# A change to a kernel

A Trainium2 kernel in Tile for eight cores. Each change is traced through the code before it is run; then its result is given, and at the end why.

## The inputs

From the reference program:

~~~python
D_MODEL = 1024
BATCH = 1
SEQ = 256
DEPTH = 2
D_MIX = D_MODEL
HG_HEADS = 4
HG_DK = 128
HG_DV = 128
HG_W = HG_HEADS * HG_DV
HG_CHUNK = 64
NSA_HEADS = 8
NSA_KV_HEADS = 2
NSA_DH = 64
NSA_G = NSA_HEADS // NSA_KV_HEADS
NSA_W = NSA_HEADS * NSA_DH
KV_W = NSA_KV_HEADS * NSA_DH
CMP_BLOCK = 32
CMP_STRIDE = 16
CMP_HIDDEN = 128
SLC_BLOCK = 64
SLC_TOPK = 16
SLC_Q_BLOCK = 64
WINDOW = 512
Q_BLOCK = 128
FORCE_SCORE = 1e4
ROPE_THETA = 500000.0
ROPE_DIM = NSA_DH // 4
PLE_DIM = 256
RMS_EPS = 1e-6
IN_SPLITS = (HG_W,) * 5 + (NSA_W,) + (KV_W,) * 6 + (3 * NSA_HEADS, NSA_W)
IN_COLS = 5 * HG_W + NSA_W + 6 * KV_W + 3 * NSA_HEADS + NSA_W
kernel_name = "hymba_hgrn2_nsa_trunk"
_drawn_inputs = setup_float32
def setup_float32(seed: int = 0) -> dict:
    key = jax.random.key(0)
    ks = jax.random.split(key, 16)
    n = jax.random.normal
    f32 = jnp.float32
    return {
        "x": n(ks[0], (BATCH, SEQ, D_MODEL), f32),
        "p": n(ks[1], (DEPTH, BATCH, SEQ, PLE_DIM), f32),
        "norm_g": 1.0 + 0.05 * n(ks[2], (DEPTH, D_MODEL), f32),
        "w_in": n(ks[3], (DEPTH, D_MODEL, IN_COLS), f32) * D_MODEL ** -0.5,
        "hgrn_lb": 0.5 * n(ks[4], (DEPTH, HG_HEADS * HG_DK), f32),
        "hgrn_onorm_g": 1.0 + 0.05 * n(ks[5], (DEPTH, HG_DV), f32),
        "nsa_qnorm_g": 1.0 + 0.05 * n(ks[6], (DEPTH, NSA_DH), f32),
        "nsa_knorm_g": 1.0 + 0.05 * n(ks[7], (DEPTH, 3, NSA_DH), f32),
        "cmp_pe": 0.1 * n(ks[8], (DEPTH, 2, CMP_BLOCK, NSA_DH), f32),
        "cmp_w1": n(ks[9], (DEPTH, 2, CMP_BLOCK * NSA_DH, CMP_HIDDEN), f32) * (CMP_BLOCK * NSA_DH) ** -0.5,
        "cmp_w2": n(ks[10], (DEPTH, 2, CMP_HIDDEN, NSA_DH), f32) * CMP_HIDDEN ** -0.5,
        "w_out": n(ks[11], (DEPTH, D_MIX, D_MODEL), f32) * (0.5 * D_MIX ** -0.5),
        "ple_norm_g": 1.0 + 0.05 * n(ks[12], (DEPTH, D_MODEL), f32),
        "w_pg": n(ks[13], (DEPTH, D_MODEL, D_MODEL), f32) * D_MODEL ** -0.5,
        "w_pp": n(ks[14], (DEPTH, PLE_DIM, D_MODEL), f32) * (0.5 * PLE_DIM ** -0.5),
    }
def setup_float32(seed=0):
    import zlib
    import numpy as np
    out = dict(_drawn_inputs(seed))
    spreads = {}
    factors = {'norm_g': 3.066,
     'hgrn_onorm_g': 7.117,
     'nsa_qnorm_g': 8.0,
     'nsa_knorm_g': 8.0,
     'cmp_pe': 7.868,
     'ple_norm_g': 24.582}
    for name, (base, spread) in spreads.items():
        noise = np.random.default_rng([zlib.crc32(name.encode()), seed]).standard_normal(out[name].shape)
        drawn = base * np.exp(spread * noise) if base else spread * noise
        out[name] = __import__('jax').numpy.asarray(drawn.astype(out[name].dtype))
    for name, factor in factors.items():
        out[name] = (out[name] * factor).astype(out[name].dtype)
    return out
def setup_inputs():
    return {k: jnp.asarray(v).astype(jnp.bfloat16) for k, v in setup_float32(0).items()}
~~~

## The kernel

This version passes the check below. Parts that the changes do not touch are left out, as marked.

~~~python
import numpy as np
import concourse.bass as bass
from concourse import mybir
F32, BF, F16 = mybir.dt.float32, mybir.dt.bfloat16, mybir.dt.float16
AF = mybir.ActivationFunctionType
OP = mybir.AluOpType
AX = mybir.AxisListType
EPS = 1e-6
G8 = [list(range(8))]
ALL = ("core_a", "core_b", "hbm")
LEV = (1, 2, 4, 8, 16, 32)
def input_shard_spec():
    return {"p": (None, None, ALL, None)}
def bc(ap, axis, n):
    a = ap.unsqueeze(axis)
    s = list(a.shape)
    s[axis] = n
    return a.to_broadcast(s)
def custom(ap, off, dims):
    return bass.AP(tensor=ap.tensor, offset=ap.offset + off, ap=[list(ap.ap[0])] + [list(d) for d in dims])
def tables():
    i = np.arange(128)
# ... lines 23 to 45 left out
    C = np.concatenate([co, co], 1).reshape(2, 128, 16).transpose(1, 0, 2)
    S = np.concatenate([-si, si], 1).reshape(2, 128, 16).transpose(1, 0, 2)
# ... lines 48 to 50 left out
def kernel(tc, ins, outs):
    nc = tc.nc
    V, A, P, T, SP = nc.vector, nc.scalar, nc.gpsimd, nc.tensor, nc.sync
    b16, h16, f32 = tables()
    tb = nc.inline_tensor(b16, name="tab_b")
    th = nc.inline_tensor(h16, name="tab_h")
    tf = nc.inline_tensor(f32, name="tab_f")
    with tc.sbuf_pool(name="sb", bufs=1) as sb, tc.psum_pool(name="ps", bufs=1) as ps, tc.manual_schedule():
        cnt = [0]
        def S(shape, dt=F32, tag=None):
            cnt[0] += 1
            return sb.tile(list(shape), dt, name=f"s{cnt[0]}", tag=tag or f"s{cnt[0]}")
        def B(i, shape=(128, 512), dt=F32):
            cnt[0] += 1
            return ps.tile(list(shape), dt, name=f"p{cnt[0]}", tag=f"b{i}")
        def mm(out, l, r, st=True, sp=True, tp=None):
            kw = {} if tp is None else {"tile_position": tp}
            return T.matmul(out, lhsT=l, rhs=r, start=st, stop=sp, skip_group_check=True, **kw)
        xs = S([128, 2, 1024], BF)
        X = ins["x"][0].rearrange("(t p) d -> p t d", p=128)
        SP.dma_start(out=xs[:, 0, :], in_=X[:, 0, :])
        A.dma_start(out=xs[:, 1, :], in_=X[:, 1, :])
        ch = S([128, 768], F16)
        A.dma_start(out=ch[:, 0:256], in_=th[:, 0:256])
        idh, nidh, m0 = ch[:, 0:128], ch[:, 128:256], ch[:, 256:384]
        masks = ch[:, 384:768].rearrange("p (l t) -> p l t", l=6)
# ... lines 77 to 85 left out
        P.dma_start(out=rows[0:16, :], in_=ins["norm_g"][:, :].rearrange("l (k p) -> (l k) p", p=128))
        P.dma_start(out=rows[16:32, :], in_=ins["ple_norm_g"][:, :].rearrange("l (k p) -> (l k) p", p=128))
        P.dma_start(out=rows[32:34, :], in_=ins["hgrn_onorm_g"][:, :])
        gq = S([128, 2, 64], BF)
        P.dma_start(out=gq[:], in_=ins["nsa_qnorm_g"][:, :].unsqueeze(0).to_broadcast([128, 2, 64]))
        gk = S([128, 2, 192], BF)
        P.dma_start(out=gk[:], in_=ins["nsa_knorm_g"][:, :, :].rearrange("l b d -> l (b d)").unsqueeze(0).to_broadcast([128, 2, 192]))
        pidr = nc.partition_id()
        pid = pidr
        pe_s = S([128, 64], BF)
        P.dma_start(out=pe_s[:], in_=ins["cmp_pe"][:, :, :, :].rearrange("l k t d -> (l k t) d"))
        cw2 = S([128, 4, 64], BF)
        P.dma_start(out=cw2[:], in_=ins["cmp_w2"][:, :, :, :].rearrange("l k h d -> h (l k) d"))
        cb = S([128, 800], BF)
# ... lines 100 to 103 left out
        idb, neg1, triT = cb[:, 0:128], cb[:, 128:384], cb[:, 384:512]
# ... lines 105 to 110 left out
        A.dma_start(out=cf[:], in_=tf[:, :])
        A.dma_start(out=cb[:], in_=tb[:, :])
        isN = SP.snap(pid // 4)
        r = SP.snap(pid % 4)
        r2 = SP.snap(r // 2)
# ... lines 116 to 118 left out
        wts = [S([128, 8, 664], BF) for _ in range(2)]
        def lin(h0, n0, per):
            return nc.s_assert_within(h0 + isN * (n0 - h0) + base + (rN if per == 128 else r2N) * per, 0, 4376 - per)
        ko = [SP.snap(lin(512 + 64 * j, 3328 + 256 * j, 64)) for j in range(2)]
        lbr = S([2, 128], BF)
        pend = []
        def ldma(dst, src):
            SP.dma_start(out=dst, in_=src)
            pend.append(dst)
            if len(pend) > 3:
                SP.keepalive_nop([SP.lower_ap(pend[-4])])
        of = {}
        def load_w(l):
            W = ins["w_in"][l].rearrange("(k p) n -> p k n", p=128)
            def ld(o, n, src):
                ldma(wts[l][:, :, o:o + n], W[:, :, bass.ds(src, n)])
            for j in range(2):
                ld(128 + 64 * j, 64, ko[j])
            if not of:
                of["q"] = SP.snap(lin(0, 2560, 128))
            ld(0, 128, of["q"])
            if l == 0:
                load_wb(0)
        def load_wb(l):
            W = ins["w_in"][l].rearrange("(k p) n -> p k n", p=128)
            def ld(o, n, src):
                ldma(wts[l][:, :, o:o + n], W[:, :, bass.ds(src, n)])
            if "v" not in of:
                of["v"] = [SP.snap(lin(1024 + 64 * j, 3456 + 256 * j, 64)) for j in range(2)]
            for j in range(2):
                ld(256 + 64 * j, 64, of["v"][j])
            ldma(wts[l][:, :, 384:408], W[:, :, 3840:3864])
            if l == 0:
                SP.dma_start(out=lbr[:], in_=ins["hgrn_lb"][:, bass.ds(r * 128, 128)])
                SP.dma_start(out=ch[:, 256:768], in_=th[:, 256:768])
                of["c"] = [SP.snap(lin(1536 + 64 * j, 3072 + 128 * j, 64)) for j in range(2)]
                of["z"] = SP.snap(lin(2048, 3864, 128))
            for j in range(2):
                ld(408 + 64 * j, 64, of["c"][j])
        def load_rest(l, pidr_n):
            W = ins["w_in"][l].rearrange("(k p) n -> p k n", p=128)
            def ldz():
                SP.dma_start(out=wts[l][:, :, 536:664], in_=W[:, :, bass.ds(of["z"], 128)])
            if pidr_n:
                load_cw1(l, (0, 1) if l == 0 else (1,))
            ldz()
        cw1 = [S([128, 32, 128], BF) for _ in range(2)]
        wo = [S([128, 1024], BF), S([128, 8, 1024], BF)]
        wg = [S([128, 8, 1024], BF) for _ in range(2)]
        wp = [S([128, 2, 1024], BF) for _ in range(2)]
        def load_cw1(l, qs=(0, 1)):
            for q in qs:
                for kv in range(2):
                    W = ins["cmp_w1"][l, kv].rearrange("(t d) h -> d t h", d=64)
                    ldma(cw1[l][kv * 64:kv * 64 + 64, 16 * q:16 * q + 16], W[:, 16 * q:16 * q + 16])
        def load_big(dst, src, nk):
            W = src.rearrange("(k p) n -> p k n", p=128)
            for k in range(nk):
                ldma(dst[:, k, :], W[:, k, :])
        load_w(0)
        xo = S([128, 256], BF)
        psb = S([32, 2, 256], BF)
        def load_post():
            for j in range(4):
                SP.dma_start(out=xo[32 * j:32 * j + 32, :], in_=ins["x"][0, bass.ds(pid * 32, 32), 256 * j:256 * j + 256])
            SP.dma_start(out=psb[:], in_=ins["p"][:, 0].rearrange("l t e -> t l e"))
            ldma(wo[0][:], ins["w_out"][0, bass.ds(pid * 128, 128), :])
            load_big(wp[0], ins["w_pp"][0], 2)
            load_big(wg[0], ins["w_pg"][0], 8)
            load_w(1)
# ... lines 189 to 192 left out
        KT = S([128, 2, 2, 256], F16)
        kcB = S([128, 2, 16], F16)
        VCB = S([64, 128], F16)
# ... lines 196 to 198 left out
        KC = [S([128, 288], F16) for _ in range(2)]
        jb = B(6, (128, 512))
        def warm(n, w=256):
            for _ in range(n):
                mm(jb[:, 0:w], ch[:, 0:128], ch[:, 0:w])
# ... lines 204 to 217 left out
        vn = V.snap(pidr % 4 * 2)
        warm(6)
        xT = [[B(2 * t + i, (128, 4, 128)) for i in range(2)] for t in range(2)]
        vare = S([128, 2], F32)
# ... lines 222 to 238 left out
        def setup_late():
            pl = B(5, (128, 2), BF)
            T.transpose(pl[:], lbr[:], idb[0:2, 0:2])
            lbt = S([128, 2], F32)
            V.tensor_copy(lbt[:], pl[:])
            lbc = S([128, 4], F32)
            P.memset(lbc[:, 0:2], 0.5)
            dl = S([128, 1], F32)
            P.tensor_tensor(dl[:], lbt[:, 1:2], lbt[:, 0:1], OP.subtract)
            A.activation(dl[:], dl[:], AF.Tanh, scale=0.5)
            P.tensor_scalar(lbc[:, 3:4], dl[:], -0.25, 0.25, OP.mult, OP.add)
            P.tensor_scalar(lbc[:, 2:3], lbc[:, 3:4], -1.0, 1.0, OP.mult, OP.add)
            nb = S([128, 2], F32)
            P.tensor_scalar(nb[:, 0:1], lbc[:, 1:2], -1.0, None, OP.mult)
            P.tensor_scalar(nb[:, 1:2], lbc[:, 3:4], -1.0, None, OP.mult)
            return lbc, nb
# ... lines 255 to 260 left out
        gon4 = S([128, 2], F32)
        P.tensor_scalar(gon4[:], gcol[:, 32:34], 0.25, None, OP.mult)
        def pe_setup():
            pp_ = B(7, (128, 128), BF)
            T.transpose(pp_[0:64, :], pe_s[:], idb)
            for l in range(2):
                for kv in range(2):
                    A.activation(KC[l][kv * 64:kv * 64 + 64, 256:288], pp_[0:64, l * 64 + kv * 32:l * 64 + kv * 32 + 32], AF.Copy)
        lbs = []
        def odd(ap, h):
            return ap.rearrange("p (b two c) -> p b two c", two=2, c=h)[:, :, 1, :]
        def hgrn(l, hg, yT):
            w = wts[l]
            if l == 0:
                lbs.append(setup_late())
            lbc, nb = lbs[0]
            def hk(k):
                return hg[:, k].rearrange("p r c -> p (r c)")
            def ht(k, t):
                return hg[:, k, 4 * t:4 * t + 4].rearrange("p r c -> p (r c)")
# ... lines 281 to 289 left out
            QK = S([128, 2, 256], F16, "hqk")
# ... lines 291 to 293 left out
            q0 = S([128, 256], F16, "hq0")
            A.activation(q0[:], qp[:], AF.Copy)
            offs = {}
            o, n, h = 0, 256, 1
# ... lines 298 to 304 left out
            def vproj(t):
                for k in range(8):
                    mm(vp[:, t, :], ht(k, t), w[:, k, 256:384], k == 0, k == 7)
            gz = B(5, (128, 2, 256))
            fill = [(j, k) for j in (1, 0) for k in range(8)]
            def gzproj(n):
                for _ in range(n):
                    if fill:
                        j, k = fill.pop(0)
                        mm(gz[:, j, :], w[:, k, 408 + j * 128:536 + j * 128], hk(k), k == 0, k == 7)
# ... lines 315 to 318 left out
            def gmat(i, n=64):
                return B(2 + i % 2, (128, 2, n))
            def update(h):
                nb_ = 256 // (2 * h)
                dst = custom(QK[:], h, [[256 - h, 2], [2 * h, nb_], [1, h]])
                mul = custom(tot[:], offs[h], [[1, 2], [2, nb_], [0, h]])
                V.tensor_tensor(dst, dst, mul, OP.mult)
            def G(i, h):
                g = gmat(i)
                for t in range(2):
                    mm(g[:, t, :].rearrange("p (b c) -> p b c", c=h), QK[:, 1, t * 128:t * 128 + 128], odd(QK[:, 0, t * 128:t * 128 + 128], h))
                return g
            oT = B(7, (128, 256))
            def PV(i, h):
                for t in range(2):
                    mm(odd(oT[:, t * 128:t * 128 + 128], h), v[:, t, :], gm[:, i, t, :].rearrange("p (b c) -> p b c", c=h), False, False)
# ... lines 335 to 340 left out
            A.activation(v[:], vp[:], AF.Copy)
            update(1)
            V.tensor_tensor(gm0[:], g0[:], bc(m0, 1, 2), OP.mult)
            z16 = S([128, 256], F32, "hz")
            tz = S([128, 2, 256], F32, "htz")
            for i in range(6):
                h = LEV[i]
                gn = G(i + 2, 2 * h)
                V.tensor_tensor(gm[:, i], g[:], bc(masks[:, i, :], 1, 2), OP.mult)
                if i < 4:
                    gzproj(4)
                if i == 1:
                    A.activation(z16[:], gz[:, 1, :], AF.Copy, scale=gon4[:, l:l + 1])
                if i == 3:
                    A.activation(tz[:], gz[:], AF.Tanh, scale=0.5)
# ... lines 356 to 358 left out
                if i == 0:
                    for t in range(2):
# ... lines 361 to 389 left out
        def nsa(l, hg, yT):
            w = wts[l]
            def hk(k):
                return hg[:, k].rearrange("p r c -> p (r c)")
            def ht(k, t):
                return hg[:, k, 4 * t:4 * t + 4].rearrange("p r c -> p (r c)")
# ... lines 396 to 398 left out
            czs, hh_, kps = [], [], []
            usq = S([128, 2, 4, 64], F32, "nusq")
            rs = S([128, 2, 4], F32, "nrs")
            UG = S([128, 2, 4, 64], F16, "nug")
            t1 = S([128, 2, 4, 16], F32, "nt1")
            t2 = S([128, 2, 4, 16], F32, "nt2")
            NR = S([128, 2, 6, 64], F16, "nNR")
            QT = S([128, 2, 256], F16, "nqt")
            gtf = S([128, 2, 24], F32, "ngtf")
            gt = S([128, 2, 6], F32, "ngt")
            def proj(t, a, b):
                for k in range(8):
                    mm(tk[t][:, a:b], ht(k, t), w[:, k, a:b], k == 0, k == 7)
            def czproj(bank):
                cz = B(bank, (128, 256))
                for k in range(8):
                    mm(cz[:], w[:, k, 408:536], hk(k), k == 0, k == 7)
                A.activation(KC[l][:, 0:256], cz[:], AF.Copy)
            def s1(t):
                A.activation(usq[:, t].rearrange("p v d -> p (v d)"), tk[t][:, 0:256], AF.Square, scale=0.125)
                V.tensor_tensor(UG[:, t], tk[t][:, 0:256].rearrange("p (v d) -> p v d", v=4), Gv[:, l], OP.mult)
            def s2(t):
                V.tensor_reduce(rs[:, t], usq[:, t], AX.X, OP.add)
                V.tensor_scalar(rs[:, t], rs[:, t], EPS, None, OP.add)
                swp = custom(UG[:, t], 8, [[64, 4], [-8, 2], [1, 8]])
                sa = (t2[:, t].rearrange("p v (a b) -> p v a b", a=2), swp, bc(ropS[:, t, :].rearrange("p (a b) -> p a b", a=2), 1, 4), OP.mult)
                if t == 0:
                    P.tensor_tensor(*sa)
                P.tensor_tensor(rs[:, t], rs[:, t], bc(mhalf[:, 0], 1, 4), OP.pow)
                return sa
            def s3(t, sa):
                V.tensor_tensor(t1[:, t], UG[:, t, :, 0:16], bc(ropC[:, t, :], 1, 4), OP.mult)
                if t == 1:
                    V.tensor_tensor(*sa)
                V.tensor_tensor(t1[:, t], t1[:, t], t2[:, t], OP.add)
                V.tensor_tensor(NR[:, t, 2:6, 16:64], UG[:, t, :, 16:64], bc(rs[:, t], 2, 48), OP.mult)
                V.tensor_tensor(NR[:, t, 2:6, 0:16], t1[:, t], bc(rs[:, t], 2, 16), OP.mult)
                (P if t else V).tensor_tensor(NR[:, t, 0:2], UG[:, t, 0:2, :], bc(rs[:, t, 0:2], 2, 64), OP.mult)
            def vgate(t):
                A.activation(Vv[:, t, :, 0:64], tk[t][:, 256:384].rearrange("p (b d) -> p b d", b=2), AF.Copy)
                A.activation(gtf[:, t], tk[t][:, 384:408], AF.Tanh, scale=0.5)
            kT, qT = [None] * 2, [None] * 2
            def trans(t):
                kT[t] = B(4 - 2 * t, (128, 2, 128))
                qT[t] = B(5 - t, (128, 2, 128))
                for hh in range(2):
                    for b in range(2):
                        mm(kT[t][hh * 64:hh * 64 + 64, b, :], NR[:, t, 4 + b, :], idh, tp=(0, hh * 64))
                mm(qT[t][:, 0, :], NR[:, t, 2:4, :].rearrange("p v d -> p (v d)"), idh)
                mm(qT[t][:, 1, :], NR[:, t, 0:2, :].rearrange("p v d -> p (v d)"), idh)
            def evac_k(t):
                for hh in range(2):
                    sl = slice(hh * 64, hh * 64 + 64)
                    A.activation(KT[sl, :, hh, t * 128:t * 128 + 128], kT[t][sl], AF.Copy)
            def conv(a, b):
                if a == 0:
                    hh_.extend([B(3 if l else 1, (128, 17)), B(7, (128, 17))])
                for j in range(a, b):
                    for kv in range(2):
                        sl = slice(kv * 64, kv * 64 + 64)
                        mm(hh_[kv][:], cw1[l][sl, j, :], KC[l][sl, j:j + 257:16], j == 0, j == 31)
            hc = S([128, 2, 17], F32, "nhc")
            ub = S([128, 2, 15], F32, "nub")
            ut = S([128, 2, 15], F32, "nut")
            hs = S([128, 2, 15], F16, "nhs")
# ... lines 464 to 473 left out
            PTC = S([64, 256], F16, "nPTC")
            den = S([128, 2, 4], F32, "nden")
            ow = S([128, 2, 4, 64], F16, "now")
            PT = [S([128, 4, 128], F16, f"nPT{i}") for i in range(3)]
            def hidden():
                for kv in range(2):
                    A.activation(hc[:, kv, :], hh_[kv][:], AF.Copy)
                eng = V if l == 0 else P
                eng.tensor_tensor(ub[:], hc[:, :, 0:15], bc(hc[:, :, 16], 2, 15), OP.add)
            def hidden2():
                A.activation(ut[:], ub[:], AF.Tanh, scale=0.5)
            def hidden3():
                V.scalar_tensor_tensor(hs[:], ut[:], 1.0, ub[:], OP.add, OP.mult)
            def kproj():
                kp = B(7, (128, 128))
                mm(kp[0:15, 0:64], hs[:, 0, :], cw2[:, 2 * l, :])
                mm(kp[0:15, 64:128], hs[:, 1, :], cw2[:, 2 * l + 1, :])
                mm(kp[32:47, 64:128], hs[:, 1, :], cw2[:, 2 * l + 1, :], tp=(0, 32))
                kps.append(kp)
            def kstat():
                kp = kps[0]
                A.activation(ksq[0:15], kp[0:15, 0:64], AF.Square, scale=1.0 / 16, accum_out=kss[0:15])
            def kstat2():
                kp = kps[0]
                (V if l == 0 else P).tensor_scalar(kss[0:15], kss[0:15], EPS, None, OP.add)
                P.tensor_tensor(kss[0:15], kss[0:15], mhalf[0:15, 0:1], OP.pow)
                A.activation(VCB[0:15, 0:64], kp[0:15, 64:128], AF.Copy, scale=0.5)
                A.activation(VCB[32:47, 64:128], kp[32:47, 64:128], AF.Copy, scale=0.5)
            def knorm():
                V.scalar_tensor_tensor(kcn[0:15], kps[0][0:15, 0:64], kss[0:15], gkc[0:15, l, :], OP.mult, OP.mult)
            def ktrans():
                kcT = B(7, (128, 16))
                for hh in range(2):
                    mm(kcT[hh * 64:hh * 64 + 64, 0:15], kcn[0:15], idh[0:15, 0:15], tp=(0, hh * 64))
                for hh in range(2):
                    sl = slice(hh * 64, hh * 64 + 64)
                    V.tensor_copy(kcB[sl, hh, 0:15], kcT[sl, 0:15])
            def cscore():
                Sc = B(7, (128, 2, 2, 16))
                for t in range(2):
                    mm(Sc[:, t], idb, bc(cneg[:, t], 1, 2), t == 0, False)
                    mm(Sc[:, t], QT[:, 1, t * 128:t * 128 + 128], kcB[:], False, True)
                V.tensor_reduce(mc[:], Sc[:], AX.X, OP.max)
                V.tensor_tensor(ec[:, :, :, 0:15], Sc[:, :, :, 0:15], bc(mc[:], 3, 15), OP.subtract)
                A.activation(ec[:, :, :, 0:15], ec[:, :, :, 0:15], AF.Exp)
            def cweight():
                V.tensor_reduce(dcm[:], ec[:], AX.X, OP.add)
                V.reciprocal(dcm[:], dcm[:])
                V.tensor_tensor(dcm[:], gt[:, :, 0:2], dcm[:], OP.mult)
                V.tensor_tensor(P16[:, :, :, 0:15], ec[:, :, :, 0:15], bc(dcm[:], 3, 15), OP.mult)
            def ctrans():
                pc = B(7, (64, 2, 128))
                for t in range(2):
                    mm(pc[:, t], P16[:, t].rearrange("p h c -> p (h c)"), idh)
                A.activation(PTC[:], pc[:].rearrange("p t q -> p (t q)"), AF.Copy)
            def gates():
                V.tensor_scalar(gt[:].rearrange("p t (b h) -> p t b h", b=3), gtf[:].rearrange("p t (b e) -> p t b e", b=3)[:, :, :, bass.ds(vn, 2)], 1.0, None, OP.add)
            def norm(t):
                V.reciprocal(den[:, t], om[t][:, :, 64])
                V.tensor_tensor(den[:, t], gt[:, t, 2:6], den[:, t], OP.mult)
                V.tensor_tensor(ow[:, t], om[t][:, :, 0:64], bc(den[:, t], 2, 64), OP.mult)
            nzs = [None]
            def zproj(a, b):
                if a == 0:
                    nzs[0] = B(0, (128, 256))
                for k in range(a, b):
                    mm(nzs[0][:], w[:, k, 536:664], hk(k), k == 0, k == 7)
            def zact():
                A.activation(tz[:], nzs[0][:], AF.Tanh, scale=0.5)
                A.activation(zz[:], nzs[0][:], AF.Copy)
            def zpool():
                P.tensor_scalar(tz[:], tz[:], 1.0, None, OP.add)
                P.tensor_tensor(zz[:], tz[:], zz[:], OP.mult)
# ... lines 547 to 551 left out
            if l == 1:
                czproj(2)
# ... lines 554 to 557 left out
            if l == 0:
                pe_setup()
# ... lines 560 to 569 left out
            if l == 0:
                czproj(7)
            else:
                conv(0, 20)
# ... lines 574 to 580 left out
            P.tensor_tensor(dN[:, 0, 0:2, :], bc(nidh, 1, 2), bc(mx[:, 0, 0:2], 2, 128), OP.mult)
# ... lines 582 to 586 left out
            if l == 1:
                conv(20, 32)
                hidden()
            V.tensor_reduce(mx[:, 1, 0:2], S1[0][:], AX.X, OP.max)
            A.activation(dN[:, 0, 2, :], nidh, AF.Copy, scale=mx[:, 0, 2:3])
            if l == 1:
                hidden2()
                hidden3()
# ... lines 595 to 598 left out
            ST = [B(2, (128, 4, 128)), B(3, (128, 4, 128)), B(4, (128, 4, 128))]
            def smm(i):
                kt, qt = ((0, 0), (0, 1), (1, 1))[i]
                if kt == qt:
                    mm(ST[i][:], idb, bc(triT, 1, 4), True, False)
                for j in range(4):
                    mm(ST[i][:, j, :], KT[:, j // 2, j % 2, kt * 128:kt * 128 + 128], QT[:, 0, qt * 128:qt * 128 + 128], kt != qt and j == 0, False)
            def expo(i):
                mm(ST[i][:], oneh[:], dN[:, 1 if i else 0], False, True)
                A.activation(PT[i][:], ST[i][:], AF.Exp)
            om = [B(5, (128, 4, 65)), B(4, (128, 4, 65))]
            yps = B(2, (128, 256))
            def om0():
                for j in range(4):
                    mm(om[0][:, j, :], PT[0][:, j, :], Vv[:, 0, j // 2, :], j == 0, True)
            def om1():
                for j in range(4):
                    mm(om[1][:, j, :], PT[1][:, j, :], Vv[:, 0, j // 2, :], j == 0, False)
                for j in range(4):
                    mm(om[1][:, j, :], PT[2][:, j, :], Vv[:, 1, j // 2, :], False, True)
            def ymm(t):
                sl = slice(t * 128, t * 128 + 128)
                for b in range(2):
                    mm(yps[:, sl], ow[:, t, 2 * b:2 * b + 2, :].rearrange("p h d -> p (h d)"), idh, t == 0 and b == 0, False)
            smm(0)
            if l == 1:
                kproj()
                kstat()
                expo(0)
                smm(1)
                smm(2)
                kstat2()
                expo(1)
                om0()
                expo(2)
                knorm()
                ktrans()
                zproj(0, 8)
                zact()
                zpool()
                gates()
                norm(0)
                cscore()
                om1()
                ymm(0)
                cweight()
                ctrans()
                norm(1)
                ymm(1)
            else:
                expo(0)
                smm(1)
                smm(2)
                conv(0, 16)
                expo(1)
                conv(16, 32)
                hidden()
                hidden2()
                hidden3()
                gates()
                om0()
                norm(0)
                expo(2)
                zproj(0, 4)
                kproj()
                kstat()
                kstat2()
                om1()
                norm(1)
                zproj(4, 8)
                knorm()
                ktrans()
                zact()
                zpool()
                ymm(0)
                ymm(1)
                cscore()
                warm(2)
                cweight()
                ctrans()
            warm(1)
            mm(yps[:], VCB[:], PTC[:], False, True)
            for t in range(2):
                sl = slice(t * 128, t * 128 + 128)
                V.scalar_tensor_tensor(yT[:].rearrange("p s t -> p (s t)")[:, sl], yps[:, sl], 0.25, zz[:, sl], OP.mult, OP.mult)
        def exchange(dst, src, pattern, **kw):
            with tc.collective(replica_groups=G8, shared_outs=[dst], sems=1) as cc:
                (s,) = cc.sems
                n = cc.remote_dma_broadcast_einops(dst, src, remote_sem=s, **{kw.get("kind", "repeat"): pattern})
                cc.wait_inc(s, n, acquire=[dst])
        def ctile(j):
            return slice(32 * j, 32 * j + 32)
        def colmm(bank, lhs, rhs, n):
            o = B(bank, (128, 256))
            for k in range(n):
                for j in range(4):
                    mm(o[ctile(j), :], lhs(k), rhs(k, j), k == 0, k == n - 1, tp=(0, 32 * j))
            return o
        def var_of(x, scale):
            vs = S([128, 1], F32)
            A.activation(junk[:, 0:256], x, AF.Square, scale=1.0 / 32, accum_out=vs[:])
            q = B(3, (128, 1))
            mm(q[:], blk, vs[:])
            v_ = S([128, 1], F32)
            V.tensor_scalar(v_[:], q[:], EPS, scale, OP.add, OP.mult if scale else OP.bypass)
            P.tensor_tensor(v_[:], v_[:], mhalf[:, 0:1], OP.pow)
            return v_
        def gains(o):
            return gcol[:, o:o + 8].rearrange("p (g f) -> p f g", f=2).unsqueeze(3).to_broadcast([128, 2, 4, 32])
        hg = hg0
        hres = xo
        for l in range(2):
            yT = S([128, 8, 32], F16)
            with tc.If(pidr < 4) as c:
                if l:
                    SP.keepalive_nop([SP.lower_ap(hg[:, 0, 0, 0:1])])
                load_rest(l, False)
                hgrn(l, hg, yT)
            with c.Else():
                if l:
                    load_cw1(1, (0,))
                    SP.keepalive_nop([SP.lower_ap(hg[:, 0, 0, 0:1])])
                load_rest(l, True)
                nsa(l, hg, yT)
            if l == 0:
                load_post()
            else:
                load_big(wo[1], ins["w_out"][1], 8)
                load_big(wp[1], ins["w_pp"][1], 2)
                load_big(wg[1], ins["w_pg"][1], 8)
            if l == 0:
# ... lines 730 to 742 left out
                load_wb(1)
# ... lines 744 to 807 left out
~~~

## The check

Each version is built for the chip and then run in the instruction-level simulator with its race detector on. The run must end, and the outputs must be finite and agree with the reference within bounds. A version can fail by a data race, a semaphore race, a deadlock, NaN or inf, wrong values, a read of memory that it has not written, or a refusal by the build. The simulator fills memory that was never written with NaN and refuses most reads of bytes that still belong to an earlier tile. Tile gives a tile its slot at its first write; tiles of one tag take their slots in the order in which the code first writes them, while other ready work may be reordered; a deadlock over slots is found when the kernel is built.

## Change 1, to the kernel above

~~~diff
--- before.py
+++ after.py
@@ -92,8 +92,10 @@
         P.dma_start(out=gk[:], in_=ins["nsa_knorm_g"][:, :, :].rearrange("l b d -> l (b d)").unsqueeze(0).to_broadcast([128, 2, 192]))
         pidr = nc.partition_id()
         pid = pidr
-        pe_s = S([128, 64], BF)
-        P.dma_start(out=pe_s[:], in_=ins["cmp_pe"][:, :, :, :].rearrange("l k t d -> (l k t) d"))
+        kvP = P.snap(pidr % 2)
+        pe_s = S([64, 64], BF)
+        for l in range(2):
+            P.dma_start(out=pe_s[32 * l:32 * l + 32, :], in_=ins["cmp_pe"][l, bass.ds(kvP, 1)].rearrange("k t d -> (k t) d"))
         cw2 = S([128, 4, 64], BF)
         P.dma_start(out=cw2[:], in_=ins["cmp_w2"][:, :, :, :].rearrange("l k h d -> h (l k) d"))
         cb = S([128, 800], BF)
@@ -137,45 +139,42 @@
             if not of:
                 of["q"] = SP.snap(lin(0, 2560, 128))
             ld(0, 128, of["q"])
-            if l == 0:
-                load_wb(0)
-        def load_wb(l):
+        def load_arm(l, isn):
             W = ins["w_in"][l].rearrange("(k p) n -> p k n", p=128)
             def ld(o, n, src):
                 ldma(wts[l][:, :, o:o + n], W[:, :, bass.ds(src, n)])
-            if "v" not in of:
-                of["v"] = [SP.snap(lin(1024 + 64 * j, 3456 + 256 * j, 64)) for j in range(2)]
+            if not isn:
+                if l == 0:
+                    SP.dma_start(out=lbr[:], in_=ins["hgrn_lb"][:, bass.ds(r * 128, 128)])
+                ldma(wc[l][:], W[:, :, bass.ds(of["cc"], 64)])
             for j in range(2):
                 ld(256 + 64 * j, 64, of["v"][j])
-            ldma(wts[l][:, :, 384:408], W[:, :, 3840:3864])
             if l == 0:
-                SP.dma_start(out=lbr[:], in_=ins["hgrn_lb"][:, bass.ds(r * 128, 128)])
                 SP.dma_start(out=ch[:, 256:768], in_=th[:, 256:768])
-                of["c"] = [SP.snap(lin(1536 + 64 * j, 3072 + 128 * j, 64)) for j in range(2)]
-                of["z"] = SP.snap(lin(2048, 3864, 128))
-            for j in range(2):
-                ld(408 + 64 * j, 64, of["c"][j])
-        def load_rest(l, pidr_n):
-            W = ins["w_in"][l].rearrange("(k p) n -> p k n", p=128)
-            def ldz():
-                SP.dma_start(out=wts[l][:, :, 536:664], in_=W[:, :, bass.ds(of["z"], 128)])
-            if pidr_n:
-                load_cw1(l, (0, 1) if l == 0 else (1,))
-            ldz()
-        cw1 = [S([128, 32, 128], BF) for _ in range(2)]
+            if isn:
+                ldma(wts[l][:, :, 384:408], W[:, :, 3840:3864])
+            else:
+                W1 = ins["cmp_w1"][l].rearrange("v s h -> (v s) h")
+                for a in range(2):
+                    ldma(cw1[l][64 * a:64 * a + 64], W1[bass.ds(nc.s_assert_within(of["w1"] + 1024 * a, 0, 3072), 1024), :].rearrange("(t d) h -> d t h", d=64))
+                for j in range(2):
+                    ld(408 + 64 * j, 64, of["c"][j])
+            SP.dma_start(out=wts[l][:, :, 536:664], in_=W[:, :, bass.ds(of["z"], 128)])
+        wc = [S([128, 8, 64], BF) for _ in range(2)]
+        cw1 = [S([128, 16, 128], BF) for _ in range(2)]
         wo = [S([128, 1024], BF), S([128, 8, 1024], BF)]
         wg = [S([128, 8, 1024], BF) for _ in range(2)]
         wp = [S([128, 2, 1024], BF) for _ in range(2)]
-        def load_cw1(l, qs=(0, 1)):
-            for q in qs:
-                for kv in range(2):
-                    W = ins["cmp_w1"][l, kv].rearrange("(t d) h -> d t h", d=64)
-                    ldma(cw1[l][kv * 64:kv * 64 + 64, 16 * q:16 * q + 16], W[:, 16 * q:16 * q + 16])
-        def load_big(dst, src, nk):
+        def load_big(dst, src, nk, k0=0):
             W = src.rearrange("(k p) n -> p k n", p=128)
-            for k in range(nk):
+            for k in range(k0, nk):
                 ldma(dst[:, k, :], W[:, k, :])
         load_w(0)
+        of["v"] = [SP.snap(lin(1024 + 64 * j, 3456 + 256 * j, 64)) for j in range(2)]
+        of["cc"] = SP.snap(nc.s_assert_within(3072 + (r % 2) * 128 + r2 * 64, 3072, 3264))
+        of["w1"] = SP.snap(nc.s_assert_within((r % 2) * 2048, 0, 2048))
+        of["c"] = [SP.snap(nc.s_assert_within(1536 + 64 * j + r * 128, 0, 1984)) for j in range(2)]
+        of["z"] = SP.snap(lin(2048, 3864, 128))
         xo = S([128, 256], BF)
         psb = S([32, 2, 256], BF)
         def load_post():
@@ -196,7 +195,9 @@
         P16 = S([128, 2, 2, 32], F16)
         ec = S([128, 2, 2, 16], F32)
         Vv = S([128, 2, 2, 65], F16)
-        KC = [S([128, 288], F16) for _ in range(2)]
+        KC = S([128, 2, 272], F16)
+        hsm = [S([128, 16], F16) for _ in range(2)]
+        hsa = [S([128, 8, 16], F16) for _ in range(2)]
         jb = B(6, (128, 512))
         def warm(n, w=256):
             for _ in range(n):
@@ -215,6 +216,9 @@
         V.memset(P16[:], 0.0)
         V.memset(ec[:], 1e-30)
         V.memset(Vv[:], 1.0)
+        V.memset(KC[:, :, 240:256], 0.0)
+        for l in range(2):
+            V.memset(hsm[l][:], 0.0)
         vn = V.snap(pidr % 4 * 2)
         warm(6)
         xT = [[B(2 * t + i, (128, 4, 128)) for i in range(2)] for t in range(2)]
@@ -260,12 +264,12 @@
         P.tensor_scalar(gkc[:], gk[0:16, :, 0:64], 0.5, None, OP.mult)
         gon4 = S([128, 2], F32)
         P.tensor_scalar(gon4[:], gcol[:, 32:34], 0.25, None, OP.mult)
+        vg = P.snap(pidr % 4 // 2 * 2)
         def pe_setup():
-            pp_ = B(7, (128, 128), BF)
-            T.transpose(pp_[0:64, :], pe_s[:], idb)
-            for l in range(2):
-                for kv in range(2):
-                    A.activation(KC[l][kv * 64:kv * 64 + 64, 256:288], pp_[0:64, l * 64 + kv * 32:l * 64 + kv * 32 + 32], AF.Copy)
+            pp_ = B(7, (128, 64), BF)
+            T.transpose(pp_[0:64, :], pe_s[:], idb[0:64, 0:64])
+            for a in range(2):
+                V.tensor_copy(KC[64 * a:64 * a + 64, :, 256:272], pp_[0:64].rearrange("p (l a t) -> p l a t", l=2, a=2)[:, :, a, :])
         lbs = []
         def odd(ap, h):
             return ap.rearrange("p (b two c) -> p b two c", two=2, c=h)[:, :, 1, :]
@@ -273,6 +277,7 @@
             w = wts[l]
             if l == 0:
                 lbs.append(setup_late())
+                pe_setup()
             lbc, nb = lbs[0]
             def hk(k):
                 return hg[:, k].rearrange("p r c -> p (r c)")
@@ -291,8 +296,14 @@
             V.tensor_scalar(tot[:, 0:256], ft[:], lbc[:, 2 * l + 1:2 * l + 2], lbc[:, 2 * l:2 * l + 1], OP.mult, OP.add)
             A.activation(QK[:, 1, :], ft[:], AF.Identity, scale=nb[:, l:l + 1], bias=lbc[:, 2 * l + 1:2 * l + 2])
             V.tensor_tensor(QK[:, 0, :], qp[:], tot[:, 0:256], OP.mult)
+            cz = B(5, (128, 256))
+            for k in range(8):
+                for a in range(2):
+                    mm(cz[64 * a:64 * a + 64], wc[l][:, k, :], hk(k), k == 0, k == 7, tp=(0, 64 * a))
             q0 = S([128, 256], F16, "hq0")
             A.activation(q0[:], qp[:], AF.Copy)
+            A.activation(KC[0:64, l, 0:256], cz[0:64], AF.Copy)
+            A.activation(KC[64:128, l, 0:240], cz[64:128, 16:256], AF.Copy)
             offs = {}
             o, n, h = 0, 256, 1
             while h <= 64:
@@ -305,13 +316,15 @@
             def vproj(t):
                 for k in range(8):
                     mm(vp[:, t, :], ht(k, t), w[:, k, 256:384], k == 0, k == 7)
-            gz = B(5, (128, 2, 256))
+            gzs = []
             fill = [(j, k) for j in (1, 0) for k in range(8)]
             def gzproj(n):
                 for _ in range(n):
                     if fill:
                         j, k = fill.pop(0)
-                        mm(gz[:, j, :], w[:, k, 408 + j * 128:536 + j * 128], hk(k), k == 0, k == 7)
+                        if not gzs:
+                            gzs.append(B(5, (128, 2, 256)))
+                        mm(gzs[0][:, j, :], w[:, k, 408 + j * 128:536 + j * 128], hk(k), k == 0, k == 7)
             gm0 = S([128, 2, 128], F16, "hgm0")
             gm = S([128, 6, 2, 64], F16, "hgm")
             gm7 = S([64, 2, 64], F16, "hgm7")
@@ -328,35 +341,51 @@
                 for t in range(2):
                     mm(g[:, t, :].rearrange("p (b c) -> p b c", c=h), QK[:, 1, t * 128:t * 128 + 128], odd(QK[:, 0, t * 128:t * 128 + 128], h))
                 return g
-            oT = B(7, (128, 256))
+            oTs = []
             def PV(i, h):
                 for t in range(2):
-                    mm(odd(oT[:, t * 128:t * 128 + 128], h), v[:, t, :], gm[:, i, t, :].rearrange("p (b c) -> p b c", c=h), False, False)
+                    mm(odd(oTs[0][:, t * 128:t * 128 + 128], h), v[:, t, :], gm[:, i, t, :].rearrange("p (b c) -> p b c", c=h), False, False)
             vproj(0)
             g0 = gmat(0, 128)
             g = G(1, 1)
             for t in range(2):
                 mm(g0[:, t, :], QK[:, 1, t * 128:t * 128 + 128], q0[:, t * 128:t * 128 + 128])
             vproj(1)
+            hh_ = B(7, (128, 17))
+            for j in range(16):
+                mm(hh_[:], cw1[l][:, j, :], KC[:, l, j:j + 257:16], j == 0, j == 15)
             A.activation(v[:], vp[:], AF.Copy)
+            hc = S([128, 17], F32, "nhc")
+            ub = S([128, 15], F32, "nub")
+            ut = S([128, 15], F32, "nut")
+            A.activation(hc[:], hh_[:], AF.Copy)
             update(1)
             V.tensor_tensor(gm0[:], g0[:], bc(m0, 1, 2), OP.mult)
+            V.tensor_tensor(gm[:, 0], g[:], bc(masks[:, 0, :], 1, 2), OP.mult)
+            A.activation(ub[:], hc[:, 0:15], AF.Identity, bias=hc[:, 16:17])
+            A.activation(ut[:], ub[:], AF.Tanh, scale=0.5)
+            P.tensor_scalar(ut[:], ut[:], 1.0, None, OP.add)
+            P.tensor_tensor(hsm[l][:, 0:15], ut[:], ub[:], OP.mult)
+            yield
             z16 = S([128, 256], F32, "hz")
             tz = S([128, 2, 256], F32, "htz")
             for i in range(6):
                 h = LEV[i]
                 gn = G(i + 2, 2 * h)
-                V.tensor_tensor(gm[:, i], g[:], bc(masks[:, i, :], 1, 2), OP.mult)
+                if i:
+                    V.tensor_tensor(gm[:, i], g[:], bc(masks[:, i, :], 1, 2), OP.mult)
                 if i < 4:
                     gzproj(4)
                 if i == 1:
-                    A.activation(z16[:], gz[:, 1, :], AF.Copy, scale=gon4[:, l:l + 1])
+                    A.activation(z16[:], gzs[0][:, 1, :], AF.Copy, scale=gon4[:, l:l + 1])
                 if i == 3:
-                    A.activation(tz[:], gz[:], AF.Tanh, scale=0.5)
+                    A.activation(tz[:], gzs[0][:], AF.Tanh, scale=0.5)
                     A.activation(tz[:], tz[:], AF.Identity, bias=ones1[:])
                     P.tensor_tensor(z16[:], tz[:, 1, :], z16[:], OP.mult)
                     P.tensor_tensor(z16[:], tz[:, 0, :], z16[:], OP.mult)
                 if i == 0:
+                    oT = B(7, (128, 256))
+                    oTs.append(oT)
                     for t in range(2):
                         mm(oT[:, t * 128:t * 128 + 128], v[:, t, :], gm0[:, t, :], t == 0, False)
                 else:
@@ -396,7 +425,7 @@
             dmy = S([128, 1], F32, "ndmy")
             A.activation(dmy[:], epsc[:], AF.Tanh)
             tk = [B(t, (128, 408)) for t in range(2)]
-            czs, hh_, kps = [], [], []
+            kps = []
             usq = S([128, 2, 4, 64], F32, "nusq")
             rs = S([128, 2, 4], F32, "nrs")
             UG = S([128, 2, 4, 64], F16, "nug")
@@ -409,11 +438,6 @@
             def proj(t, a, b):
                 for k in range(8):
                     mm(tk[t][:, a:b], ht(k, t), w[:, k, a:b], k == 0, k == 7)
-            def czproj(bank):
-                cz = B(bank, (128, 256))
-                for k in range(8):
-                    mm(cz[:], w[:, k, 408:536], hk(k), k == 0, k == 7)
-                A.activation(KC[l][:, 0:256], cz[:], AF.Copy)
             def s1(t):
                 A.activation(usq[:, t].rearrange("p v d -> p (v d)"), tk[t][:, 0:256], AF.Square, scale=0.125)
                 V.tensor_tensor(UG[:, t], tk[t][:, 0:256].rearrange("p (v d) -> p v d", v=4), Gv[:, l], OP.mult)
@@ -450,17 +474,7 @@
                 for hh in range(2):
                     sl = slice(hh * 64, hh * 64 + 64)
                     A.activation(KT[sl, :, hh, t * 128:t * 128 + 128], kT[t][sl], AF.Copy)
-            def conv(a, b):
-                if a == 0:
-                    hh_.extend([B(3 if l else 1, (128, 17)), B(7, (128, 17))])
-                for j in range(a, b):
-                    for kv in range(2):
-                        sl = slice(kv * 64, kv * 64 + 64)
-                        mm(hh_[kv][:], cw1[l][sl, j, :], KC[l][sl, j:j + 257:16], j == 0, j == 31)
-            hc = S([128, 2, 17], F32, "nhc")
-            ub = S([128, 2, 15], F32, "nub")
-            ut = S([128, 2, 15], F32, "nut")
-            hs = S([128, 2, 15], F16, "nhs")
+            hs = S([128, 2, 16], F16, "nhs")
             ksq = S([16, 64], F32, "nksq")
             kss = S([16, 1], F32, "nkss")
             kc1 = S([16, 64], F32, "nkc1")
@@ -475,20 +489,13 @@
             den = S([128, 2, 4], F32, "nden")
             ow = S([128, 2, 4, 64], F16, "now")
             PT = [S([128, 4, 128], F16, f"nPT{i}") for i in range(3)]
-            def hidden():
-                for kv in range(2):
-                    A.activation(hc[:, kv, :], hh_[kv][:], AF.Copy)
-                eng = V if l == 0 else P
-                eng.tensor_tensor(ub[:], hc[:, :, 0:15], bc(hc[:, :, 16], 2, 15), OP.add)
-            def hidden2():
-                A.activation(ut[:], ub[:], AF.Tanh, scale=0.5)
-            def hidden3():
-                V.scalar_tensor_tensor(hs[:], ut[:], 1.0, ub[:], OP.add, OP.mult)
+            def hcopy():
+                P.tensor_copy(hs[:], hsa[l][:, bass.ds(vg, 2), :])
             def kproj():
                 kp = B(7, (128, 128))
-                mm(kp[0:15, 0:64], hs[:, 0, :], cw2[:, 2 * l, :])
-                mm(kp[0:15, 64:128], hs[:, 1, :], cw2[:, 2 * l + 1, :])
-                mm(kp[32:47, 64:128], hs[:, 1, :], cw2[:, 2 * l + 1, :], tp=(0, 32))
+                mm(kp[0:15, 0:64], hs[:, 0, 0:15], cw2[:, 2 * l, :])
+                mm(kp[0:15, 64:128], hs[:, 1, 0:15], cw2[:, 2 * l + 1, :])
+                mm(kp[32:47, 64:128], hs[:, 1, 0:15], cw2[:, 2 * l + 1, :], tp=(0, 32))
                 kps.append(kp)
             def kstat():
                 kp = kps[0]
@@ -535,7 +542,7 @@
             nzs = [None]
             def zproj(a, b):
                 if a == 0:
-                    nzs[0] = B(0, (128, 256))
+                    nzs[0] = B(3, (128, 256))
                 for k in range(a, b):
                     mm(nzs[0][:], w[:, k, 536:664], hk(k), k == 0, k == 7)
             def zact():
@@ -549,14 +556,10 @@
             sa0 = s2(0)
             proj(1, 0, 256)
             s1(1)
-            if l == 1:
-                czproj(2)
             proj(0, 256, 408)
             sa1 = s2(1)
             s3(0, sa0)
             proj(1, 256, 408)
-            if l == 0:
-                pe_setup()
             vgate(0)
             if l == 1:
                 vgate(1)
@@ -567,10 +570,7 @@
                 vgate(1)
             s3(1, sa1)
             S0 = B(5, (128, 4, 128))
-            if l == 0:
-                czproj(7)
-            else:
-                conv(0, 20)
+            zproj(0, 8)
             mm(S0[:], idb, bc(tri, 1, 4), True, False)
             trans(1)
             for b in range(2):
@@ -578,20 +578,15 @@
             evac_k(1)
             V.tensor_copy(QT[:, :, 128:256], qT[1][:])
             V.tensor_reduce(mx[:, 0, :], S0[:], AX.X, OP.max)
+            zact()
             P.tensor_tensor(dN[:, 0, 0:2, :], bc(nidh, 1, 2), bc(mx[:, 0, 0:2], 2, 128), OP.mult)
             S1 = [B(b, (128, 2, 256)) for b in range(2)]
             for b in range(2):
                 mm(S1[b][:], idb, bc(neg1, 1, 2), True, False)
             for b in range(2):
                 mm(S1[b][:], QT[:, 0, 128:256], KT[:, b], False, True)
-            if l == 1:
-                conv(20, 32)
-                hidden()
             V.tensor_reduce(mx[:, 1, 0:2], S1[0][:], AX.X, OP.max)
             A.activation(dN[:, 0, 2, :], nidh, AF.Copy, scale=mx[:, 0, 2:3])
-            if l == 1:
-                hidden2()
-                hidden3()
             A.activation(dN[:, 0, 3, :], nidh, AF.Copy, scale=mx[:, 0, 3:4])
             V.tensor_reduce(mx[:, 1, 2:4], S1[1][:], AX.X, OP.max)
             for j in range(4):
@@ -621,61 +616,28 @@
                 for b in range(2):
                     mm(yps[:, sl], ow[:, t, 2 * b:2 * b + 2, :].rearrange("p h d -> p (h d)"), idh, t == 0 and b == 0, False)
             smm(0)
-            if l == 1:
-                kproj()
-                kstat()
-                expo(0)
-                smm(1)
-                smm(2)
-                kstat2()
-                expo(1)
-                om0()
-                expo(2)
-                knorm()
-                ktrans()
-                zproj(0, 8)
-                zact()
-                zpool()
-                gates()
-                norm(0)
-                cscore()
-                om1()
-                ymm(0)
-                cweight()
-                ctrans()
-                norm(1)
-                ymm(1)
-            else:
-                expo(0)
-                smm(1)
-                smm(2)
-                conv(0, 16)
-                expo(1)
-                conv(16, 32)
-                hidden()
-                hidden2()
-                hidden3()
-                gates()
-                om0()
-                norm(0)
-                expo(2)
-                zproj(0, 4)
-                kproj()
-                kstat()
-                kstat2()
-                om1()
-                norm(1)
-                zproj(4, 8)
-                knorm()
-                ktrans()
-                zact()
-                zpool()
-                ymm(0)
-                ymm(1)
-                cscore()
-                warm(2)
-                cweight()
-                ctrans()
+            zpool()
+            expo(0)
+            smm(1)
+            smm(2)
+            hcopy()
+            expo(1)
+            om0()
+            expo(2)
+            kproj()
+            kstat()
+            kstat2()
+            gates()
+            norm(0)
+            knorm()
+            om1()
+            ktrans()
+            ymm(0)
+            cscore()
+            norm(1)
+            cweight()
+            ymm(1)
+            ctrans()
             warm(1)
             mm(yps[:], VCB[:], PTC[:], False, True)
             for t in range(2):
@@ -710,22 +672,29 @@
         for l in range(2):
             yT = S([128, 8, 32], F16)
             with tc.If(pidr < 4) as c:
+                load_arm(l, False)
                 if l:
                     SP.keepalive_nop([SP.lower_ap(hg[:, 0, 0, 0:1])])
-                load_rest(l, False)
-                hgrn(l, hg, yT)
+                    load_big(wo[1], ins["w_out"][1], 8)
+                hgen = hgrn(l, hg, yT)
+                next(hgen)
             with c.Else():
+                load_arm(l, True)
                 if l:
-                    load_cw1(1, (0,))
+                    load_big(wo[1], ins["w_out"][1], 4)
                     SP.keepalive_nop([SP.lower_ap(hg[:, 0, 0, 0:1])])
-                load_rest(l, True)
-                nsa(l, hg, yT)
+                    load_big(wo[1], ins["w_out"][1], 8, 4)
             if l == 0:
                 load_post()
             else:
-                load_big(wo[1], ins["w_out"][1], 8)
                 load_big(wp[1], ins["w_pp"][1], 2)
                 load_big(wg[1], ins["w_pg"][1], 8)
+            exchange(hsa[l][:], hsm[l][:], "R p f -> S p R f")
+            with tc.If(pidr < 4) as c:
+                for _ in hgen:
+                    pass
+            with c.Else():
+                nsa(l, hg, yT)
             if l == 0:
                 hpart = S([128, 8, 256], F16)
                 for c4 in range(4):
@@ -740,7 +709,6 @@
                 hrec = S([128, 8, 256], F16)
                 exchange(hrec[:], hpart[:], "R p S f -> S p R f", kind="rearrange")
                 SP.keepalive_nop([SP.lower_ap(hrec[:, 0, 0:1])])
-                load_wb(1)
             else:
                 hrec = S([128, 8, 32], F16)
                 exchange(hrec[:], yT[:], "R p S f -> S p R f", kind="rearrange")
~~~

### Trace

1. Hunks in order.
 - `pe_s` becomes [64,64], loaded by two P DMAs at `kvP = pidr % 2`.
 - `load_wb`, `load_rest` and `load_cw1` become `load_arm(l, isn)`. New `wc`, halved `cw1`, and `of[...]` snaps after `load_w(0)`.
 - `KC` becomes one [128,2,272] tile; new `hsm` [128,16] and `hsa` [128,8,16] per layer, plus memsets.
 - `pe_setup` moves to hgrn. New `cz` in bank 5, lazy `gzs` in bank 5, `hh_` in bank 7, lazy `oT` in bank 7, and a `yield`.
 - nsa loses its conv and hidden work, gains `hcopy`, moves `zproj` to bank 3, and from `smm(0)` on uses one order for both layers.
 - The driver splits into If/Else, exchange of `hsm` into `hsa`, and a second If/Else. `load_wb(1)` is removed.

2. Are the dynamic weight addresses right? For core r, `cc = 3072 + (r%2)*128 + r2*64` gives r=0: 3072, r=1: 3200, r=2: 3136, r=3: 3264, which is kv r%2 and group r//2. The old NSA columns for j were 3072+128j with a step of 64 per group, so these agree. For r=3, `w1` is 2048; slices start at 2048 and 3072, each 1024 rows, ending at 4096 of the 4096 rows of "(v s)". Slice a holds taps 16a to 16a+15 on partitions 64a to 64a+63, shape [64,16,128], equal to `cw1[l][64a:64a+64]`. `c` is 1536+64j+128r, at most 1984, inside its assert. The lines defining `base` and `rN` are left out, but `lin` is reused unchanged for "v" and "z".

3. Is every weight column that is read also written? HGRN: q and k come from `load_w`; v at 256:384, c at 408:536, z at 536:664, `wc`, `cw1`, and `lbr` at l=0 come from `load_arm`. NSA: 0:256 comes from `load_w`, then v, 384:408 and 536:664. `proj` stops at 408 and `zproj` reads 536:664, so the absent 408:536 has no printed NSA reader. Layer 1's removed `load_wb(1)` is covered by `load_arm(1, ...)`. `ch[:,256:768]` is loaded in both arms at l=0. `wo[1]` gets chunks 0..7 in If, and 0..3 then 4..7 in Else.

4. Does the folded convolution index correctly? `KC[0:64]` column c is token c; `KC[64:128]` column c is token c+16, for c<240. For j=0 the columns are 0,16,...,256; for j=7, 7,...,263; for j=15, 15,...,271, inside 272. Block 14 at j=15 reads column 239: token 239 with tap 15, and token 255 with tap 31. Block 15 reads lower columns 240:256, set by `V.memset(KC[:, :, 240:256], 0.0)`, so it is finite and unused afterwards. Column group 16 is the positional term: after the transpose, the columns of `pp_` are (l, a, t), and half a goes to partitions 64a, matching the taps. All 272 columns on both halves are written for the layer in use. One 128-row contraction sums both halves, 16 trips with start at j=0 and stop at j=15.

5. Are the new PE groups safe in bank 5? `cz[0:64]` and `cz[64:128]` alternate with both starts at k=0. The Trainium skill says a start clears bits over the bank times the written quadrants only, so quadrants 0-1 and 2-3 do not clear each other. It also says different column tiles may access one bank at once. Output partitions 0 and 64 match tp (0,0) and (0,64). ACT evacuates `cz` before `gzproj` first writes `gzs[0]`, so the tag order closes.

6. Can bank 7 in hgrn deadlock? `pp_` is written, then read by two V copies; `hh_` is written after `vproj(1)` and read into `hc` by ACT; `oT` is first written at i=0, after the yield. Each owner's reads precede the next owner's first write. Making `oT` lazy removes nothing needed: `PV` takes `oTs[0]`, and i=0 appends it. Lines 361-389 are left out.

7. Does a PSUM tile straddle the yield and meet the exchange or the other arm? Before it, `vp` is copied to `v`, `g0` goes to `gm0`, `g` goes to `gm[:,0]`, and `hh_` goes to `hc`. The loop skips the i=0 multiply through `if i:`, so `g` is not read again at i=0. `q0` and `QK` have consumed `qp`. SBUF tiles do straddle; `lbc` and `nb`, made in layer 0's If and read in layer 1's If, already lived that way.

8. Is the hidden value the same? Old: (tanh(u/2)+1)*u on V. New: ACT forms `ub` with bias `hc[:,16:17]`, then tanh, and P adds 1 and multiplies into `hsm[l][:,0:15]`. All operands of the P ops are in SBUF. Column 15 is zero from the memset, and NSA cores send zeros from the same memset.

9. Does the exchange deliver the right slots? Receiver slot R holds sender R's [128,16]. `vg = pidr%4//2*2`: cores 4,5 read slots 0,1; cores 6,7 read 2,3. Slot order is kv 0 then kv 1, so `hs[:,0]` is k and `hs[:,1]` is v. `hsa[l]` has no other writer, and `wait_inc(..., acquire=[dst])` precedes `hcopy`. Separate tiles per layer leave no reuse hazard. Every core reaches the exchange, and no HGRN instruction before it needs an NSA result of that layer, so no cross-core cycle appears.

10. NSA banks. `zproj(0,8)` writes bank 3; `zact` reads it twice on ACT; ST[1] in bank 3 is first written at `smm(1)`, later. Printed transposes use 4,5 and 2,4; S1 uses 0,1. Bank 7: kp is read by `kstat`, `kstat2` and `knorm`, then come kcT, Sc and pc, each evacuated before the next. `gates` precedes `norm(0)` and `cweight`. Bank 4: expo(2) reads ST[2] before om1. Bank 2: expo(0) reads ST[0] before ymm(0), and the start on ymm(0)'s first matmul still precedes ymm(1) and the final accumulation.

11. Does the `pend` throttle cross arms? At l=0, If appends wc, v0, v1, cw1a0, cw1a1, c0, c1. Else's first append makes `pend[-4]` = cw1a1, a buffer its core never loads. A wait inside Else on a DMA of the untaken arm would hang. Both arms already wrote `wts[l][:,:,536:664]` by SP DMA and reused the same bank tags. The old code also issued such nops on HGRN cores after the If for `cw1` chunks loaded only in Else. The If-to-Else direction for a nop is new, and the printed lines do not settle it fully; it stays as a residual risk.

12. Space: `cw1` falls by 8192 bytes per partition, `wc` adds 2048, and the rest is a few hundred bytes. The total shrinks.

13. Weighing: addresses, taps, slots and bank hand-offs all close. The riskiest new access is NSA's read of `hsa[l]`, closed by `cc.wait_inc(s, n, acquire=[dst])` and the memset of `hsm`. The sibling-arm nop of step 11 is the main remaining doubt, and would show as a hang. The forecast is a pass.

Verdict before the run: it passes the check (chance of passing: 72 in 100).

### Result

The version passed the check.

## Why change 1 passed

A near version read memory that it had not written, or went out of bounds:

~~~text
concourse.bass_interp.WorkerFailure: Worker process crashed during simulation: 5 (exit code 1), 6 (exit code 1), 7 (exit code 1), 8 (exit code 1)
Worker 5 raised RuntimeError: Attempt to read data for sbuf tensor s2_105 (id: 7) accessed memory that's partially uninitialized
(The other workers' errors are in this exception's `raised`, and on stderr.)
~~~

From that version to this one:

~~~diff
--- before.py
+++ after.py
@@ -150,9 +150,9 @@
             for j in range(2):
                 ld(256 + 64 * j, 64, of["v"][j])
+            if l == 0:
+                SP.dma_start(out=ch[:, 256:768], in_=th[:, 256:768])
             if isn:
                 ldma(wts[l][:, :, 384:408], W[:, :, 3840:3864])
             else:
-                if l == 0:
-                    SP.dma_start(out=ch[:, 256:768], in_=th[:, 256:768])
                 W1 = ins["cmp_w1"][l].rearrange("v s h -> (v s) h")
                 for a in range(2):
~~~

The place that could most easily have broken is the second half of `ch`. In the earlier kernel `load_w(0)` called `load_wb(0)` on every core before any `tc.If`, so `SP.dma_start(out=ch[:, 256:768], in_=th[:, 256:768])` ran everywhere. The change moves that load into `load_arm`, which runs inside the arms. It stays whole because it stands under `if l == 0:`, above `if isn:`; both `load_arm(l, False)` and `load_arm(l, True)` reach it.

In the near version the same two lines stood in the `else:` of `if isn:`, so only cores with `pidr < 4` loaded the half. The message names `s2`. The first two `S` calls are `xs` and `ch`, so `s2` is `ch`; "partially uninitialized" fits, since `A.dma_start(out=ch[:, 0:256]` ran on all cores. Workers 5 to 8 are likely the four NSA cores, counted from 1.

The read itself is not printed. The printed users of `m0` and `masks` are in `hgrn`, and the printed `warm` calls keep `w=256`. A likely reader is a wider `warm` in the left-out lines. The rule, from the check, is that memory never written may as a rule not be read. The other new data path, `hsm` to `hsa`, is ordered by `cc.wait_inc(s, n, acquire=[dst])`.

On a chip. No chip run of this version is shown, and a pass in the simulator leaves that open.

The trace in hindsight. The forecast was right. Step 3 decided it with "`ch[:,256:768]` is loaded in both arms at l=0", but the last step ranked `hsa` as riskiest and did not mention `ch`.

One phrase in step 4 is too wide: "Block 15 reads lower columns 240:256, set by `V.memset(KC[:, :, 240:256], 0.0)`". On partitions 0 to 63 the copy into `KC[0:64, l, 0:256]` overwrites those columns; the zeros remain only on 64 to 127. Block 15 is still unused.

Step 11's count is right: seven appends in If, so Else's first gives `pend[-4]` as the second `cw1` chunk. The pass settles that open doubt for the build and simulator: no hang. Step 2 rested on left-out `base` and `rN`.

To carry over. When a load that ran on every core moves into the arms of an `If`, check that each arm whose core may read any byte that the load writes, including in later shared code, still issues the load, unless something else writes those bytes.
